# A change to a kernel

A Trainium2 kernel in Tile. Each change is traced through the code before it is run; then its result is given, and at the end why.

## The inputs

From the reference program:

~~~python
D_MODEL = 1024
BATCH = 1
SEQ = 1024
DEPTH = 2
DEC_BATCH = 1
DEC_SEQ = 32
PAST_LEN = 512
CHUNK = 64
Q_BLOCK = 128
N_MIXERS = 2
N_SSD = (DEPTH + 1) // 2
N_SB = DEPTH // 2
SSD_EXPAND = 2
D_INNER = SSD_EXPAND * D_MODEL
SSD_HEADDIM = 64
SSD_HEADS = D_INNER // SSD_HEADDIM
SSD_GROUPS = 8
SSD_HPG = SSD_HEADS // SSD_GROUPS
SSD_STATE = 128
SSD_CONV = 4
CONV_DIM = D_INNER + 2 * SSD_GROUPS * SSD_STATE
D_IN_PROJ = 2 * D_INNER + 2 * SSD_GROUPS * SSD_STATE + SSD_HEADS
SB_HEADS = 16
SB_HEADDIM = D_MODEL // SB_HEADS
SB_SCALE = 1.0 / math.sqrt(SB_HEADDIM)
D_FF = 4 * D_MODEL
EPS = 1e-6
kernel_name = 'hybrid_ssd_stickbreaking_stream_step'
_first_inputs = setup_inputs
_narrow_inputs = setup_inputs
~~~

The reference program's inputs, by name, type and shape:

~~~text
x_prompt: float32 [1, 1024, 1024]
x_sample: float32 [1, 32, 1024]
state_ssm: float32 [1, 1, 32, 64, 128]
state_conv: float32 [1, 1, 3, 4096]
cache_k: float32 [1, 1, 512, 16, 64]
cache_v: float32 [1, 1, 512, 16, 64]
norm_mix: float32 [2, 1024]
norm_mlp: float32 [2, 1024]
ssd_in_w: float32 [1, 1024, 6176]
ssd_conv_w: float32 [1, 4, 4096]
ssd_conv_b: float32 [1, 4096]
ssd_dt_bias: float32 [1, 32]
ssd_a_log: float32 [1, 32]
ssd_d: float32 [1, 32]
ssd_norm_w: float32 [1, 2048]
ssd_out_w: float32 [1, 2048, 1024]
sb_qkv_w: float32 [1, 1024, 3072]
sb_q_gain: float32 [1, 64]
sb_k_gain: float32 [1, 64]
sb_out_w: float32 [1, 1024, 1024]
mlp_up: float32 [2, 1024, 4096]
mlp_down: float32 [2, 4096, 1024]
~~~

## The kernel

This version passes the check below. Parts that the changes do not touch are left out, as marked.

~~~python
from contextlib import ExitStack
import concourse.bass as bass
import concourse.tile as tile
from concourse import mybir
from concourse._compat import with_exitstack
F32 = mybir.dt.float32
F32R = mybir.dt.float32r
BF16 = mybir.dt.bfloat16
AF = mybir.ActivationFunctionType
ALU = mybir.AluOpType
PSUM = bass.MemoryType.PSUM
D = 1024
SEQ = 1024
DEC = 32
T = SEQ + DEC
KD = D // 128
NG = 3
GW = T // NG
GRP = [slice(g * GW, (g + 1) * GW) for g in range(NG)]
EPS = 1e-6
PAST = 512
C_ONES = 0
C_BLK = 128
C_ID = 256
C_MASK = 384
C_NMIX = 512
C_NMLP = C_NMIX + 16
C_CW = C_NMLP + 16
C_CB = C_CW + 128
C_SC = C_CB + 32
C_DTB = C_SC + 96
C_AL = C_DTB + 1
C_DS = C_AL + 1
C_NW = C_DS + 16
C_QG = C_NW + 16
# ... lines 36 to 47 stand in the diff
    while j < m:
        side[j]()
        j += 1
def late(make, n):
    box = []
    def go(i):
        if i == 0:
            box.extend(make())
            assert len(box) == n, len(box)
        box[i]()
    return [lambda i=i: go(i) for i in range(n)]
@with_exitstack
def hybrid_step(ctx: ExitStack, tc: tile.TileContext, xt, cst, cbf, w_in, w_out, w_up0, w_dn0, w_qkv, w_o,
                w_up1, w_dn1, ssm0, ck, cv, y_o, pssm_o, sssm_o, conv_o, pk_o, v_o):
    nc = tc.nc
    ve, sc, gp, te = nc.vector, nc.scalar, nc.gpsimd, nc.tensor
    dma = nc.sync.dma_start
    cp = ctx.enter_context(tc.tile_pool(name="cp", bufs=1))
    ap = ctx.enter_context(tc.tile_pool(name="ap", bufs=1))
    wp = ctx.enter_context(tc.tile_pool(name="wp", bufs=2))
    hx = ctx.enter_context(tc.tile_pool(name="hx", bufs=1))
    dp = ctx.enter_context(tc.tile_pool(name="dp", bufs=1, space=bass.MemoryType.DRAM))
    cs = cp.tile([128, NC_COLS], F32, name="cs", tag="cs")
    cb16 = cp.tile([128, 320], BF16, name="cb16", tag="cb16")
    ident = cs[:, C_ID:C_ID + 128]
    ones = cs[:, C_ONES:C_ONES + 128]
    blk = cs[:, C_BLK:C_BLK + 128]
    def col(c, n=1):
        return cs[:, c:c + n]
    rstd = ap.tile([128, T], F32, name="rstd", tag="rstd")
    xg = {}
    def load_w(src, name, split=True):
        if isinstance(src, bass.AP):
            st = wp.tile([128, 1024], F32, name=f"ws_{name}", tag="ws", bufs=2)
            dma(st, src)
            if not split:
                return st
        else:
            st = src
        hi = wp.tile([128, 1024], F32R, name=f"wh_{name}", tag="wh", bufs=3)
        lo = wp.tile([128, 1024], F32R, name=f"wl_{name}", tag="wl", bufs=3)
# ... lines 89 to 95 stand in the diff
            box["w"] = w() if callable(w) else load_w(src, name)
            box["ps"] = [pp.tile([128, 512], F32, name=f"ps_{name}_{g}", tag=tag) for g in range(NG)]
        def kstep(k):
            if k == 0:
                start()
            wh, wl = box["w"]
            xh, xl = xs[k]
            c = k * (1024 // nk) + f0
            for i, (a, b) in enumerate(((wh, xh), (wh, xl), (wl, xh))):
                for g in range(NG):
                    te.matmul(box["ps"][g][:, :GW], a[:, c:c + 128], b[:, GRP[g]],
                              start=(k == 0 and i == 0), stop=(k == nk - 1 and i == 2))
            if k == nk - 1:
                if mid:
                    mid()
                for g in range(NG):
                    evac(g, box["ps"][g][:, :GW])
        def gstep(g, k0):
            if k0 == 0:
                if g == 0:
# ... lines 116 to 131 stand in the diff
            f()
    def xsplit(d, x, gain, name):
        h = ap.tile([128, T], F32R, name=f"xh_{name}", tag=f"xh{d}")
        l = ap.tile([128, T], F32R, name=f"xl_{name}", tag=f"xl{d}")
        if gain is None:
            sc.activation(h, x, AF.Copy)
            ve.tensor_tensor(l, x, h.bitcast(F32), op=ALU.subtract)
        else:
            sc.activation(h, x, AF.Copy, scale=gain)
            ve.scalar_tensor_tensor(l, x, gain, h.bitcast(F32), op0=ALU.mult, op1=ALU.subtract)
        xg[d] = (h, l)
# ... lines 143 to 148 stand in the diff
        ve.scalar_tensor_tensor(q, m, -0.5, q, op0=ALU.mult, op1=ALU.mult)
        ve.scalar_tensor_tensor(out, q, 1.5, out, op0=ALU.add, op1=ALU.mult)
    def colsum(pp, tag, lhs, x, name):
        out = []
        for g in range(NG):
            ps = pp.tile([128, 512], F32, name=f"ss_{name}{g}", tag=tag)
            te.matmul(ps[:, :GW], lhs, x[:, GRP[g]], start=True, stop=True)
            out.append(ps)
        return out
    class Norm:
        def __init__(self, gain_col, tp, name, tag="sq", bufs=2):
            self.tp, self.name, self.gain, self.tag, self.bufs = tp, name, gain_col, tag, bufs
            self.n = 0
        def scratch(self, name):
            return self.tp.tile([128, T], F32, name=f"{name}_{self.name}", tag=self.tag, bufs=self.bufs)
        def add(self, d, x, sq=None, add=None):
            xsplit(d, x, col(self.gain + d), f"{self.name}{d}")
            s = self.scratch(f"sq{d}") if self.n else rstd
            if sq is gp:
                gp.tensor_tensor(s, x, x, op=ALU.mult)
            else:
                sc.activation(s, x, AF.Square)
            if self.n:
                (add or (ve if self.n == KD - 1 else gp)).tensor_tensor(rstd, rstd, s, op=ALU.add)
            self.n += 1
        def finish(self, pp, tag="g"):
            newton(colsum(pp, tag, ones, rstd, self.name), D, rstd, self.scratch("m"), self.scratch("q"))
    def ssd_layer():
# ... lines 177 to 179 left out
        st = ExitStack()
        with st:
            sp = st.enter_context(tc.tile_pool(name="sp", bufs=1))
            qp = st.enter_context(tc.tile_pool(name="qp", bufs=2))
            first = ExitStack()
            pg = first.enter_context(tc.tile_pool(name="p0", bufs=8, space=PSUM))
# ... lines 186 to 190 left out
            nm = Norm(C_NMIX, qp, "n0", tag="cv")
            for d in range(KD):
                x = hx.tile([128, T], F32, name=f"x0_{d}", tag=f"h{d}")
                dma(x, xt[d])
                if d == 0:
                    dma(cs, cst)
                nm.add(d, x, gp if d % 2 else sc, ve)
            dma(cb16, cbf)
# ... lines 199 to 205 left out
            v, dt, u, s, s2, q, acs, rs = (P32(n) for n in ("dtv", "dt", "dtu", "dts", "dts2", "dtq", "acs", "rs"))
            ve.memset(v[:, 256:SW], 0.0)
            def dt_evac(g, ps):
                t0, t1 = g * GW, (g + 1) * GW
                for sg in range(5):
                    lo, hi = max(256 * sg, t0), min(256 * sg + 256, t1, T)
                    if lo < hi:
                        p0, c0 = (32 * sg, lo - 256 * sg) if sg < 4 else (0, lo - 768)
                        ve.tensor_tensor(v[p0:p0 + 32, c0:c0 + hi - lo], ps[96:128, lo - t0:hi - t0],
                                         rstd[96:128, lo:hi], op=ALU.mult)
            def dt_chain():
                na = qp.tile([128, 1], F32, name="na", tag="na", bufs=1)
                sc.activation(na, col(C_AL), AF.Exp)
                sc.activation(v, v, AF.Identity, bias=col(C_DTB))
                sc.activation(u, v, AF.Abs)
                sc.activation(u, u, AF.Exp, scale=-1.0)
# ... lines 222 to 266 left out
            def conv_tile(g, kind):
# ... lines 268 to 272 left out
                def evac(gi, ps):
# ... lines 274 to 286 left out
                    a = qp.tile([128, T + 6], F32, name=f"cv_{g}{kind}", tag="cv", bufs=2)
# ... lines 288 to 298 left out
            def z_tile(g, j):
                fi = 6 * g + 4 + j
                box = {}
                def slot():
                    if g == 7:
                        return hx.tile([128, T], F32, name=f"z_{g}{j}", tag=f"h{j}")
                    return qp.tile([128, T], F32, name=f"z_{g}{j}", tag=f"z{j}", bufs=1)
                def evac(gi, ps):
# ... lines 307 to 311 left out
                        t = qp.tile([128, T + 6], F32, name=f"zt_{g}{j}", tag="cv", bufs=2)
# ... lines 313 to 316 left out
            def scan_thunks(g):
                out = []
                box = {}
                def stage_a(c):
                    w = 128 if c < 8 else 32
                    tk = slice(128 * c, 128 * c + w)
                    B, C, x0, x1 = (slots[g, k] for k in ("B", "C", "x0", "x1"))
                    ab = qp.tile([128, 4, 128], F32, name=f"ab_{g}_{c}", tag="ab", bufs=3)
                    dma(ab[:, :, :w], acs_d[4 * g:4 * g + 4, tk].partition_broadcast(128))
                    A = pa.tile([128, 512], F32, name=f"pa_{g}_{c}", tag="pa", bufs=2)
                    te.matmul(A[0:w, 0:w], B[:, tk], C[:, tk], start=True, stop=True)
                    te.transpose(A[0:w, 128:256], x0[:, tk], ident)
                    te.transpose(A[0:w, 256:384], x1[:, tk], ident)
                    te.transpose(A[0:w, 384:512], B[:, tk], ident)
                    cbm = qp.tile([128, 128], F32, name=f"cbm_{g}_{c}", tag="cbm")
                    ve.tensor_tensor(cbm[0:w, :w], A[0:w, 0:w], cs[0:w, C_MASK:C_MASK + w], op=ALU.mult)
                    L = qp.tile([128, 4, 128], F32, name=f"L_{g}_{c}", tag="L")
                    for h in range(4):
                        ve.tensor_scalar(L[0:w, h, :w], ab[0:w, h, :w], naT[0:w, c, 4 * g + h:4 * g + h + 1], 0.0,
                                         op0=ALU.add, op1=ALU.min)
                    sc.activation(L[0:w, :, :w], L[0:w, :, :w], AF.Exp)
                    ve.tensor_tensor(L[0:w, :, :w], L[0:w, :, :w], cbm[0:w, None, :w].to_broadcast([w, 4, w]), op=ALU.mult)
                    xd = qp.tile([128, 2, 256], F32, name=f"xd_{g}_{c}", tag="xd")
                    xv = A[0:w, 128:384].rearrange("p (h d) -> p h d", d=64)
                    for i, src in enumerate((dtT, ddT)):
                        ve.tensor_tensor(xd[0:w, i, :].rearrange("p (h d) -> p h d", d=64), xv,
                                         src[0:w, c, 4 * g:4 * g + 4, None].to_broadcast([w, 4, 64]), op=ALU.mult)
                    bt = qp.tile([128, 128], F32, name=f"bt_{g}_{c}", tag="bt")
                    sc.activation(bt[0:w, :], A[0:w, 384:512], AF.Copy)
                    if c > 0:
                        sc.activation(ab[:, :, :w], ab[:, :, :w], AF.Exp)
                        gp.tensor_tensor(ab[:, :, :w], ab[:, :, :w],
                                         C[:, None, tk].to_broadcast([128, 4, w]), op=ALU.mult)
                    box[c] = (L, xd, bt, ab)
                def stage_b(c):
                    w = 128 if c < 8 else 32
                    tk = slice(128 * c, 128 * c + w)
                    L, xd, bt, ce = box.pop(c)
                    if c == 8:
                        h = qp.tile([128, 256], F32, name=f"h0_{g}", tag="hst", bufs=3)
                        dma(h, ssm0[g])
                    elif c == 0:
                        h = None
                    else:
                        h = box["h"]
                    Bp = pa.tile([128, 512], F32, name=f"pb_{g}_{c}", tag="pb", bufs=2)
                    te.matmul(Bp[:, 256:512], bt[0:w, :], xd[0:w, 1, :], start=True, stop=True)
                    for hd in range(4):
                        o = Bp[64 * (hd % 2):64 * (hd % 2) + 64, 128 * (hd // 2):128 * (hd // 2) + w]
                        te.matmul(o, xd[0:w, 0, 64 * hd:64 * hd + 64], L[0:w, hd, :w], start=True, stop=(h is None))
                        if h is not None:
                            te.matmul(o, h[:, 64 * hd:64 * hd + 64], ce[:, hd, :w], start=False, stop=True)
                    hn = qp.tile([128, 256], F32, name=f"h_{g}_{c}", tag="hst", bufs=3)
                    if h is None:
                        ve.tensor_copy(hn, Bp[:, 256:512])
                    else:
                        ht = qp.tile([128, 256], F32, name=f"ht_{g}_{c}", tag="ht", bufs=1)
                        gp.tensor_tensor(ht.rearrange("p (h d) -> p h d", d=64), h.rearrange("p (h d) -> p h d", d=64),
                                         een[:, 4 * g:4 * g + 4, c, None].to_broadcast([128, 4, 64]), op=ALU.mult)
                        ve.tensor_tensor(hn, ht, Bp[:, 256:512], op=ALU.add)
                    for j in range(2):
                        x = slots[g, f"x{j}"]
                        ve.scalar_tensor_tensor(x[:, tk], x[:, tk], col(C_DS + 2 * g + j), Bp[:, 128 * j:128 * j + w],
                                                op0=ALU.mult, op1=ALU.add)
                    box["h"] = hn
                    if c == 7:
                        dma(pssm_o[g], hn)
                    if c == 8:
                        dma(sssm_o[g], hn)
                for c in range(9):
                    out.append(lambda c=c: stage_a(c))
                    if c > 0:
                        out.append(lambda c=c: stage_b(c - 1))
                out.append(lambda: stage_b(8))
                return out
            def gate(g):
                ys = [slots[g, f"x{j}"] for j in range(2)]
                box = {}
                def scratch(n):
                    return qp.tile([128, T + 6], F32, name=f"{n}_{g}", tag="cv", bufs=2)[:, :T]
                def a():
                    box["s"] = [scratch(f"gs{j}") for j in range(2)]
                    for j in range(2):
                        gp.tensor_tensor(ys[j], ys[j], slots[g, f"z{j}"], op=ALU.mult)
                        sc.activation(box["s"][j], ys[j], AF.Square)
                    gp.tensor_tensor(box["s"][0], box["s"][0], box["s"][1], op=ALU.add)
                def b():
                    m = qp.tile([128, T], F32, name=f"gm_{g}", tag="gm", bufs=1)
                    newton(colsum(pa, "pb", ones, box["s"][0], f"g{g}"), 256, box["s"][1], m, box["s"][0])
                def c():
                    for j in range(2):
                        ve.scalar_tensor_tensor(ys[j], ys[j], col(C_NW + 2 * g + j), box["s"][1],
                                                op0=ALU.mult, op1=ALU.mult)
                        dma(yn_d[2 * g + j], ys[j])
                return [a, b, c]
            run(gemm(None, [xg[k] for k in range(KD)], pg, dt_evac, "dt", w=lambda: w48, mid=lambda: nm.finish(pg)))
            run(conv_tile(0, "B"))
            run(conv_tile(0, "C"))
            dt_chain()
            run(conv_tile(0, "x0"))
            run(conv_tile(0, "x1"))
            dt_tokens()
            first.close()
            pg = st.enter_context(tc.tile_pool(name="pg", bufs=4, space=PSUM, reuse_waits="tile"))
            pa = st.enter_context(tc.tile_pool(name="pa", bufs=2, space=PSUM, reuse_waits="tile"))
            for g in range(8):
                main, side = [], scan_thunks(g)
                gt = gate(g - 1) if g > 0 else []
                if g > 0:
                    main += z_tile(g - 1, 0) + z_tile(g - 1, 1)
                if g < 7:
                    for k in ("B", "C", "x0", "x1"):
                        main += gt[0:1] + conv_tile(g + 1, k)
# ... lines 430 to 436 stand in the diff
            X = load_x(xt, (2, 3, 4, 5, 0, 1, 6, 7))
            main = []
            for b in range(2):
                main += late(lambda b=b: down_block(w_out[b], load_o(yn_d, b, sp, lambda i: f"pre{i % 2}", 1), X, pg,
# ... lines 441 to 455 stand in the diff
            if j == 0:
                box["w"] = load_w(src[dpair], f"{name}_{dpair}")
            return box["w"]
        for dpair in range(4):
# ... lines 460 to 466 stand in the diff
    def mlp(X, w_up, w_dn, mp, pp, name, done):
        mids = {}
        def up(f):
            def evac(g, ps):
                if g == 0:
                    mids[f] = (mp.tile([128, T], F32R, name=f"mh_{name}{f}", tag="mh", bufs=6),
                               mp.tile([128, T], F32R, name=f"ml_{name}{f}", tag="ml", bufs=6))
                h, l = mids[f]
                v = mp.tile([128, GW], F32, name=f"v_{name}{f}{g}", tag="v", bufs=3)
                ve.scalar_tensor_tensor(v, ps, 0.0, rstd[:, GRP[g]], op0=ALU.max, op1=ALU.mult)
                sc.activation(h[:, GRP[g]], v, AF.Square)
                gp.tensor_tensor(v, v, v, op=ALU.mult)
                ve.tensor_tensor(l[:, GRP[g]], v, h[:, GRP[g]].bitcast(F32), op=ALU.subtract)
            run(gemm(w_up[f], [xg[k] for k in range(KD)], pp, evac, f"u{name}{f}"))
        for f in range(6):
            up(f)
        for b in range(8):
            run(down_block(w_dn[b], [mids[4 * b + i] for i in range(4)], X, pp, f"d{name}{b}",
# ... lines 485 to 559 stand in the diff
                r = slice(64 * h, 64 * h + 64)
# ... lines 561 to 567 stand in the diff
                        te.matmul(z[:, :nn], a[r, qb], b[r, kc], start=(t == 0), stop=(t == 2 and pc < nz - 1))
# ... lines 569 to 645 stand in the diff
        for d in range(KD):
            dma(X[d], src[d])
        return X
    def load_o(src, b, tp, tag, bufs=2, mids=False):
        xs = []
        for i in range(4):
            y = tp.tile([128, T], F32, name=f"yl_{tp.name}{b}{i}", tag=tag(i) if callable(tag) else tag, bufs=bufs)
            dma(y, src[4 * b + i])
            if mids:
                xs.append((tp.tile([128, T], F32R, name=f"yh_{tp.name}{b}{i}", tag="mh", bufs=6),
                           tp.tile([128, T], F32R, name=f"yo_{tp.name}{b}{i}", tag="ml", bufs=6)))
                sc.activation(xs[i][0], y, AF.Copy)
                ve.tensor_tensor(xs[i][1], y, xs[i][0].bitcast(F32), op=ALU.subtract)
            else:
                xsplit(4 * (b % 2) + i, y, None, f"y{b}{i}")
                xs.append(xg[4 * (b % 2) + i])
        return xs
# ... lines 663 to 670 stand in the diff
            run(down_block(w_out[b], load_o(yn_d, b, mp, "sq", mids=b == 3), X, pp, f"o{b}",
                           (lambda d: nm.add(d, X[d])) if b == 3 else None))
        nm.finish(pp)
        def done(d):
            dma(x_d[d], X[d])
            nm2.add(d, X[d])
# ... lines 677 to 685 stand in the diff
        mlp(X, w_up1, w_dn1, mp, pp, "b", lambda d: dma(y_o[d], X[d]))
def _layout(i):
    import ml_dtypes
    import numpy as np
    def tiles(w, kt, fw):
        k, f = w.shape
        a = w.reshape(k // (128 * kt), kt, 128, f // fw, fw).transpose(0, 3, 2, 1, 4)
        return np.ascontiguousarray(a.reshape(k // (128 * kt), f // fw, 128, kt * fw))
    def cols(v):
        return v.reshape(-1, 128).T
    a = {}
    x = np.concatenate([i["x_prompt"][0], i["x_sample"][0]], axis=0)
    a["xt"] = np.ascontiguousarray(x.T).reshape(KD, 128, T)
# ... lines 699 to 706 left out
    c[:, C_CW:C_CW + 128] = i["ssd_conv_w"][0].reshape(4, 32, 128).transpose(2, 1, 0).reshape(128, 128)
    c[:, C_CB:C_CB + 32] = cols(i["ssd_conv_b"])
    c[:, C_SC:C_SC + 96] = i["state_conv"][0, 0].reshape(3, 32, 128).transpose(2, 1, 0).reshape(128, 96)
# ... lines 710 to 713 left out
    c[:, C_QG] = np.tile(i["sb_q_gain"][0], 2)
    c[:, C_KG] = np.tile(i["sb_k_gain"][0], 2)
    a["cst"] = c
    b = np.zeros((128, 320), np.float32)
    b[:, 0:128] = np.eye(128)
    b[:, 128:256] = np.where(r[None] >= r[:, None], -1e30, 0.0)
    b[:64, 256:288] = np.where(r[None, :32] >= r[:64, None] % 32, -1e30, 0.0)
    a["cbf"] = b.astype(ml_dtypes.bfloat16)
    w = i["ssd_in_w"][0]
    f = []
    for g in range(8):
        for s in (4096 + 128 * g, 5120 + 128 * g, 2048 + 256 * g, 2176 + 256 * g, 256 * g, 256 * g + 128):
            f.append(w[:, s:s + 128])
# ... lines 727 to 733 stand in the diff
        a[f"w_up{l}"] = tiles(i["mlp_up"][l], 8, 128)[0]
        a[f"w_dn{l}"] = tiles(i["mlp_down"][l], 4, 256)
    a["ssm0"] = np.ascontiguousarray(i["state_ssm"][0, 0].reshape(8, 256, 128).transpose(0, 2, 1))
    a["ck"] = np.ascontiguousarray(i["cache_k"][0, 0].reshape(PAST, D).T).reshape(8, 128, PAST)
    a["cv"] = np.ascontiguousarray(i["cache_v"][0, 0].reshape(4, 128, 8, 128).transpose(2, 1, 0, 3))
    return a
_INS = ["xt", "cst", "cbf", "w_in", "w_out", "w_up0", "w_dn0", "w_qkv", "w_o", "w_up1", "w_dn1", "ssm0", "ck", "cv"]
_OUTS = {"y": (KD, 128, T), "pssm": (8, 128, 256), "sssm": (8, 128, 256), "conv": (128, 32, 6),
         "pk": (8, 128, T), "v": (8, 128, T)}
def kernel(**inputs):
# ... lines 744 to 749 left out
    for n in _INS:
        arrays[f"in_{n}"] = lay[n]
        args.append(nc.dram_tensor(f"in_{n}", lay[n].shape, mybir.dt.from_np(lay[n].dtype), kind="ExternalInput").ap())
    for n, s in _OUTS.items():
        args.append(nc.dram_tensor(f"out_{n}", s, F32, kind="ExternalOutput").ap())
# ... lines 755 to 758 left out
def _unlay(o):
    import numpy as np
    c = np.ascontiguousarray
    def tokens(a):
        return a.reshape(D, T).T
    y, k, v = tokens(o["y"]), tokens(o["pk"]), tokens(o["v"])
    conv = o["conv"].transpose(2, 1, 0).reshape(6, 4096)
    ps, ss = (c(o[n].transpose(0, 2, 1)).reshape(1, 1, 32, 64, 128) for n in ("pssm", "sssm"))
    heads = (1, 1, -1, 16, 64)
    return (c(y[None, :SEQ]), c(y[None, SEQ:]), ps, c(conv[None, None, 0:3]),
            c(k[:SEQ]).reshape(heads), c(v[:SEQ]).reshape(heads), ss, c(conv[None, None, 3:6]),
            c(k[SEQ:]).reshape(heads), c(v[SEQ:]).reshape(heads))
~~~

## The check

Each version is built for the chip and then run in the instruction-level simulator with its race detector on. The run must end, and the outputs must be finite and agree with the reference within bounds. A version can fail by a data race, a semaphore race, a deadlock, NaN or inf, wrong values, a read of memory that it has not written, or a refusal by the build. The simulator fills memory that was never written with NaN and refuses most reads of bytes that still belong to an earlier tile. Tile gives a tile its slot at its first write; tiles of one tag take their slots in the order in which the code first writes them, while other ready work may be reordered; a deadlock over slots is found when the kernel is built.

## Change 1, to the kernel above

~~~diff
--- before.py
+++ after.py
@@ -36,12 +36,12 @@
 C_KG = C_QG + 1
 C_HALF = C_KG + 1
 NC_COLS = C_HALF + 4
-def weave(main, side):
+def weave(main, side, lead=0):
     n, m = len(main), len(side)
     j = 0
     for i, f in enumerate(main):
         f()
-        want = (i + 1) * m // n
+        want = max(i + 1 - lead, 0) * m // (n - lead)
         while j < want:
             side[j]()
             j += 1
@@ -89,7 +89,7 @@
         sc.activation(hi, st, AF.Copy)
         ve.tensor_tensor(lo, st, hi.bitcast(F32), op=ALU.subtract)
         return hi, lo
-    def gemm(src, xs, pp, evac, name, f0=0, w=None, tag="g", gmajor=False, mid=None):
+    def gemm(src, xs, pp, evac, name, f0=0, w=None, tag="g", gmajor=False, mid=None, step=4):
         box = {}
         nk = len(xs)
         def start():
@@ -116,16 +116,16 @@
                     box["w"] = w() if callable(w) else load_w(src, name)
                 box["ps"] = pp.tile([128, 512], F32, name=f"ps_{name}_{g}", tag=tag)
             wh, wl = box["w"]
-            for k in range(k0, min(k0 + 4, nk)):
+            for k in range(k0, min(k0 + step, nk)):
                 xh, xl = xs[k]
                 c = k * (1024 // nk) + f0
                 for i, (a, b) in enumerate(((wh, xh), (wh, xl), (wl, xh))):
                     te.matmul(box["ps"][:, :GW], a[:, c:c + 128], b[:, GRP[g]],
                               start=(k == 0 and i == 0), stop=(k == nk - 1 and i == 2))
-            if k0 + 4 >= nk:
+            if k0 + step >= nk:
                 evac(g, box["ps"][:, :GW])
         if gmajor:
-            return [lambda g=g, k=k: gstep(g, k) for g in range(NG) for k in range(0, nk, 4)]
+            return [lambda g=g, k=k: gstep(g, k) for g in range(NG) for k in range(0, nk, step)]
         return [lambda k=k: kstep(k) for k in range(nk)]
     def run(thunks):
         for f in thunks:
@@ -143,6 +143,8 @@
     def newton(pss, n, out, m, q):
         for g, ps in enumerate(pss):
             ve.tensor_scalar(m[:, GRP[g]], ps[:, :GW], 1.0 / n, EPS, op0=ALU.mult, op1=ALU.add)
+        rsqrt(m, out, q)
+    def rsqrt(m, out, q):
         sc.activation(out, m, AF.Ln)
         sc.activation(out, out, AF.Exp, scale=-0.5)
         sc.activation(q, out, AF.Square)
@@ -430,7 +432,7 @@
                         gt = gt[1:]
                 else:
                     main += gt[0:1] + z_tile(7, 0) + gt[1:2] + z_tile(7, 1) + gt[2:3]
-                weave(main, side)
+                weave(main, side, 4)
             dma(conv_o, cvo)
             gt = gate(7)
             gt[0]()
@@ -441,15 +443,15 @@
                                                     f"o{b}", gmajor=True), 24)
             run(main[:5] + gt[1:2] + main[5:10] + gt[2:] + main[10:])
         return yn_d, X
-    def mlp_pools(st, name):
+    def mlp_pools(st, stp, name):
         mp = st.enter_context(tc.tile_pool(name=f"mp{name}", bufs=2, reuse_waits="tile"))
-        pp = st.enter_context(tc.tile_pool(name=f"pp{name}", bufs=8, space=PSUM, reuse_waits="tile"))
+        pp = stp.enter_context(tc.tile_pool(name=f"pp{name}", bufs=8, space=PSUM, reuse_waits="tile"))
         return mp, pp
     def accum(X, d):
         def f(g, ps):
             ve.tensor_tensor(X[d][:, GRP[g]], X[d][:, GRP[g]], ps, op=ALU.add)
         return f
-    def down_block(src, xs, X, pp, name, done=None, gmajor=False):
+    def down_block(src, xs, X, pp, name, done=None, gmajor=False, step=4):
         out = []
         box = {}
         def weights(dpair, j):
@@ -460,7 +462,7 @@
             for j in range(2):
                 d = 2 * dpair + j
                 out += gemm(None, xs, pp, accum(X, d), f"{name}_{d}", f0=128 * j,
-                            w=lambda dpair=dpair, j=j: weights(dpair, j), gmajor=gmajor)
+                            w=lambda dpair=dpair, j=j: weights(dpair, j), gmajor=gmajor, step=step)
                 if done:
                     out.append(lambda d=d: done(d))
         return out
@@ -485,75 +487,94 @@
                            done if b == 7 else None))
             for f in range(4 * b + 6, min(4 * b + 10, 32)):
                 up(f)
-    def attention(o_d, x_d, aa):
+    def attention(o_d, x_d, aa, pp, close_pp):
         at = aa.enter_context(tc.tile_pool(name="at", bufs=2, reuse_waits="tile"))
-        pg = aa.enter_context(tc.tile_pool(name="atg", bufs=2, space=PSUM, reuse_waits="tile"))
-        pz = aa.enter_context(tc.tile_pool(name="atz", bufs=3, space=PSUM, reuse_waits="tile"))
-        pw = aa.enter_context(tc.tile_pool(name="atw", bufs=2, space=PSUM, reuse_waits="tile"))
-        po = aa.enter_context(tc.tile_pool(name="ato", bufs=1, space=PSUM, reuse_waits="tile"))
+        pools = {}
         xs = [xg[k] for k in range(KD)]
         data = {}
-        def project(hp, j):
+        extras = []
+        done = [0]
+        def project(hp, j, first=False):
             box = {}
-            nm = f"{'qkv'[j]}{hp}"
+            nm = f"{'kqv'[j]}{hp}"
+            pt, tag = (pp, "g") if first else (pools["w"], "w")
             def evac(g, ps):
                 if g == 0:
                     box["r"] = at.tile([128, T], F32, name=f"raw_{nm}", tag="raw", bufs=3)
                 ve.tensor_tensor(box["r"][:, GRP[g]], ps, rstd[:, GRP[g]], op=ALU.mult)
                 if g == NG - 1:
-                    (finish_v if j == 2 else finish_qk)()
-            def finish_v():
+                    parts = vparts() if j == 2 else qkparts()
+                    if first:
+                        run(parts)
+                    else:
+                        parts[0]()
+                        extras.extend((done[0] + (3 if j == 2 else 6), f) for f in parts[1:])
+            def vparts():
                 r = box["r"]
-                dma(v_o[hp], r)
                 V = at.tile([128, 9, 128], F32, name=f"V_{hp}", tag="V", bufs=2)
-                for c0, n in ((0, 4), (4, 4), (8, 1)):
-                    ps = pw.tile([128, 4, 128], F32, name=f"vt_{hp}{c0}", tag="w")
+                data[hp, "V"] = V
+                def tr(c0, n):
+                    ps = pt.tile([128, 4, 128], F32, name=f"vt_{hp}{c0}", tag=tag)
                     w = 32 if c0 == 8 else 128
                     for c in range(c0, c0 + n):
                         te.transpose(ps[0:w, c - c0, :], r[:, 128 * c:128 * c + w], ident)
                     sc.activation(V[0:w, c0:c0 + n, :], ps[0:w, :n, :], AF.Copy)
-                data[hp, "V"] = V
-            def finish_qk():
+                    if c0 == 8:
+                        data[hp, "ready"] = True
+                return [lambda: dma(v_o[hp], r), lambda: tr(0, 4), lambda: tr(4, 4), lambda: tr(8, 1)]
+            def qkparts():
                 r = box["r"]
-                sq = at.tile([128, T], F32, name=f"sq_{nm}", tag="p", bufs=2)
+                sq = at.tile([128, T], F32, name=f"sq_{nm}", tag="sq", bufs=1)
                 m = at.tile([128, T], F32, name=f"hm_{nm}", tag="hm", bufs=1)
                 rs = at.tile([128, T], F32, name=f"rs_{nm}", tag="rs", bufs=1)
-                sc.activation(sq, r, AF.Square)
-                newton(colsum(pw, "w", blk, sq, nm), 64, rs, m, sq)
-                ve.scalar_tensor_tensor(r, r, col(C_QG if j == 0 else C_KG), rs, op0=ALU.mult, op1=ALU.mult)
-                h = hx.tile([128, SEQ], F32R, name=f"h_{nm}", tag=f"h{4 * (hp % 2) + 2 * j}")
-                l = hx.tile([128, SEQ], F32R, name=f"l_{nm}", tag=f"h{4 * (hp % 2) + 2 * j + 1}")
-                sc.activation(h, r[:, :SEQ], AF.Copy)
-                ve.tensor_tensor(l, r[:, :SEQ], h.bitcast(F32), op=ALU.subtract)
-                data[hp, j] = (h, l)
-                if j == 1:
-                    dma(pk_o[hp], r)
-                    ks = at.tile([128, DEC], F32, name=f"ks_{hp}", tag="ks", bufs=2)
-                    ve.tensor_copy(ks, r[:, SEQ:])
-                    data[hp, "ks"] = ks
-                else:
-                    qs = at.tile([128, 2 * DEC], F32, name=f"qs_{hp}", tag="qs", bufs=2)
-                    gp.memset(qs, 0.0)
-                    ve.tensor_copy(qs[0:64, 0:DEC], r[0:64, SEQ:])
-                    ve.tensor_copy(qs[64:128, DEC:], r[64:128, SEQ:])
-                    data[hp, "qs"] = qs
-            return gemm(w_qkv[3 * hp + j], xs, pg, evac, nm, gmajor=True)
-        def attend(hp):
-            box = {}
-            def stick(z, W, np_, nm):
-                p = at.tile([128, T], F32, name=f"p_{nm}", tag="p", bufs=2)
-                b = at.tile([128, T], F32, name=f"b_{nm}", tag="b", bufs=2)
-                c = 0
-                for ps, w in z:
-                    sc.activation(p[0:np_, c:c + w], ps[0:np_, :w], AF.Sigmoid, scale=-0.125)
-                    sc.activation(b[0:np_, c:c + w], ps[0:np_, :w], AF.Sigmoid, scale=0.125)
-                    c += w
-                ve.tensor_tensor_scan(p[0:np_, 1:W][:, ::-1], p[0:np_, 1:W][:, ::-1], p[0:np_, 1:W][:, ::-1], 1.0,
-                                      op0=ALU.mult, op1=ALU.bypass)
-                gp.tensor_tensor(b[0:np_, 0:W - 1], b[0:np_, 0:W - 1], p[0:np_, 1:W], op=ALU.mult)
-                return b
-            def stage_a(i, h):
-                (qh, ql), (kh, kl) = data[hp, 0], data[hp, 1]
+                def stat(g):
+                    ps = pt.tile([128, 512], F32, name=f"ss_{nm}{g}", tag=tag)
+                    te.matmul(ps[:, :GW], blk, sq[:, GRP[g]], start=True, stop=True)
+                    ve.tensor_scalar(m[:, GRP[g]], ps[:, :GW], 1.0 / 64, EPS, op0=ALU.mult, op1=ALU.add)
+                    if g == NG - 1:
+                        rest()
+                def rest():
+                    rsqrt(m, rs, sq)
+                    ve.scalar_tensor_tensor(r, r, col(C_KG if j == 0 else C_QG), rs, op0=ALU.mult, op1=ALU.mult)
+                    h = hx.tile([128, SEQ], F32R, name=f"h_{nm}", tag=f"h{4 * (hp % 2) + 2 * j}")
+                    l = hx.tile([128, SEQ], F32R, name=f"l_{nm}", tag=f"h{4 * (hp % 2) + 2 * j + 1}")
+                    sc.activation(h, r[:, :SEQ], AF.Copy)
+                    ve.tensor_tensor(l, r[:, :SEQ], h.bitcast(F32), op=ALU.subtract)
+                    data[hp, j] = (h, l)
+                    if j == 0:
+                        dma(pk_o[hp], r)
+                        ks = at.tile([128, DEC], F32, name=f"ks_{hp}", tag="ks", bufs=2)
+                        ve.tensor_copy(ks, r[:, SEQ:])
+                        data[hp, "ks"] = ks
+                    else:
+                        qs = at.tile([128, 2 * DEC], F32, name=f"qs_{hp}", tag="qs", bufs=2)
+                        gp.memset(qs, 0.0)
+                        ve.tensor_copy(qs[0:64, 0:DEC], r[0:64, SEQ:])
+                        ve.tensor_copy(qs[64:128, DEC:], r[64:128, SEQ:])
+                        data[hp, "qs"] = qs
+                return [lambda: sc.activation(sq, r, AF.Square)] + [lambda g=g: stat(g) for g in range(NG)]
+            return gemm(w_qkv[3 * hp + j], xs, pp if first else pools["g"], evac, nm, gmajor=not first, step=1)
+        def stick(z, W, np_, nm):
+            p = at.tile([128, SEQ], F32, name=f"p_{nm}", tag="p", bufs=2)
+            b = at.tile([128, SEQ], F32, name=f"b_{nm}", tag="b", bufs=3)
+            c = 0
+            for ps, w in z:
+                sc.activation(p[0:np_, c:c + w], ps[0:np_, :w], AF.Sigmoid, scale=-0.125)
+                sc.activation(b[0:np_, c:c + w], ps[0:np_, :w], AF.Sigmoid, scale=0.125)
+                c += w
+            ve.tensor_tensor_scan(p[0:np_, 1:W][:, ::-1], p[0:np_, 1:W][:, ::-1], p[0:np_, 1:W][:, ::-1], 1.0,
+                                  op0=ALU.mult, op1=ALU.bypass)
+            gp.tensor_tensor(b[0:np_, 0:W - 1], b[0:np_, 0:W - 1], p[0:np_, 1:W], op=ALU.mult)
+            return b
+        class Unit:
+            def __init__(self, hp, i, h):
+                self.hp, self.i, self.h = hp, i, h
+                self.cost = 0.375 * (i + 1) + 0.1
+                self.pieces = [(c0, min(4, i + 1 - c0)) for c0 in range(0, i + 1, 4)]
+                self.ps, self.wt = {}, {}
+            def scores(self):
+                hp, i, h = self.hp, self.i, self.h
+                (kh, kl), (qh, ql) = data[hp, 0], data[hp, 1]
                 W = 128 * (i + 1)
                 nz = 1 if W <= 512 else 2
                 n = W // nz
@@ -561,7 +582,7 @@
                 qb = slice(128 * i, 128 * i + 128)
                 zs = []
                 for pc in range(nz):
-                    z = pz.tile([128, 512], F32, name=f"z_{hp}{i}{h}{pc}", tag="z")
+                    z = pools["z"].tile([128, 512], F32, name=f"z_{hp}{i}{h}{pc}", tag="z")
                     nn = max(n, 256)
                     kc = slice(pc * n, pc * n + nn)
                     for t, (a, b) in enumerate(((qh, kh), (qh, kl), (ql, kh))):
@@ -569,77 +590,122 @@
                     if pc == nz - 1:
                         te.matmul(z[:, n - 128:n], cb16[:, 0:128], cb16[:, 128:256], start=False, stop=True)
                     zs.append((z, n))
-                box[i, h] = stick(zs, W, 128, f"{hp}{i}{h}")
-            def stage_b(i, h):
-                b = box.pop((i, h))
+                self.b = stick(zs, W, 128, f"{hp}{i}{h}")
+            def transposes(self, c0, n):
+                nm = f"{self.hp}{self.i}{self.h}{c0}"
+                ps = pools["w"].tile([128, 4, 128], F32, name=f"wt_{nm}", tag="w")
+                for c in range(n):
+                    te.transpose(ps[:, c, :], self.b[:, 128 * (c0 + c):128 * (c0 + c) + 128], ident)
+                wt = at.tile([128, 4, 128], F32, name=f"wts_{nm}", tag="wt", bufs=3)
+                if c0 == 0:
+                    sc.activation(wt[:, :n, :], ps[:, :n, :], AF.Copy)
+                else:
+                    ve.tensor_copy(wt[:, :n, :], ps[:, :n, :])
+                self.wt[c0] = wt
+            def products(self, c0, n):
+                hp, i, h = self.hp, self.i, self.h
                 V = data[hp, "V"]
-                if h == 0:
-                    box["o"] = po.tile([128, 512], F32, name=f"o_{hp}{i}", tag="o")
-                o = box["o"]
-                for c0 in range(0, i + 1, 4):
-                    n = min(4, i + 1 - c0)
-                    ps = pw.tile([128, 4, 128], F32, name=f"wt_{hp}{i}{h}{c0}", tag="w")
-                    for c in range(n):
-                        te.transpose(ps[:, c, :], b[:, 128 * (c0 + c):128 * (c0 + c) + 128], ident)
-                    wt = at.tile([128, 4, 128], F32, name=f"wts_{hp}{i}{h}{c0}", tag="wt", bufs=3)
-                    if c0 == 0:
-                        sc.activation(wt[:, :n, :], ps[:, :n, :], AF.Copy)
-                    else:
-                        ve.tensor_copy(wt[:, :n, :], ps[:, :n, :])
-                    for c in range(n):
-                        te.matmul(o[64 * h:64 * h + 64, :128], V[:, c0 + c, 64 * h:64 * h + 64], wt[:, c, :],
-                                  start=(c0 + c == 0), stop=(c0 + c == i))
-                if h == 1:
-                    sc.activation(data[hp, "O"][:, 128 * i:128 * i + 128], o[:, :128], AF.Copy)
-            def sample_a():
+                if h == 0 and c0 == 0:
+                    data[hp, "o"] = pools["o"].tile([128, 512], F32, name=f"o_{hp}{i}", tag="o")
+                o = data[hp, "o"]
+                for c in range(n):
+                    te.matmul(o[64 * h:64 * h + 64, :128], V[:, c0 + c, 64 * h:64 * h + 64], self.wt[c0][:, c, :],
+                              start=(c0 + c == 0), stop=(c0 + c == i))
+                if h == 1 and c0 + n == i + 1:
+                    O = data[hp, "O"]
+                    sc.activation(O[:, 128 * i:128 * i + 128], o[:, :128], AF.Copy)
+                    if i == 7:
+                        dma(o_d[hp], O)
+        class Sample:
+            cost = 4.0
+            pieces = [(0, 5)]
+            def __init__(self, hp):
+                self.hp = hp
+            def scores(self):
+                hp = self.hp
                 data[hp, "O"] = at.tile([128, T], F32, name=f"O_{hp}", tag="O", bufs=1)
                 k = at.tile([128, PAST], F32, name=f"ck_{hp}", tag="ck", bufs=1)
                 dma(k, ck[hp])
-                c = at.tile([128, 4, 128], F32, name=f"cv_{hp}", tag="cvs", bufs=1)
-                dma(c, cv[hp])
-                box["cv"] = c
-                z0 = pz.tile([128, 512], F32, name=f"zs_{hp}", tag="z")
-                z1 = pz.tile([128, 512], F32, name=f"zt_{hp}", tag="z")
+                self.cv = at.tile([128, 4, 128], F32, name=f"cv_{hp}", tag="cvs", bufs=1)
+                dma(self.cv, cv[hp])
+                z0 = pools["z"].tile([128, 512], F32, name=f"zs_{hp}", tag="z")
+                z1 = pools["z"].tile([128, 512], F32, name=f"zt_{hp}", tag="z")
                 qs = data[hp, "qs"]
                 te.matmul(z0[0:64, :PAST], qs, k, start=True, stop=True)
                 te.matmul(z1[0:64, :DEC], qs, data[hp, "ks"], start=True, stop=False)
                 te.matmul(z1[0:64, :DEC], cb16[:, 0:64], cb16[:, 256:288], start=False, stop=True)
-                box["s"] = stick([(z0, PAST), (z1, DEC)], PAST + DEC, 64, f"s{hp}")
-            def sample_b():
-                b = box.pop("s")
-                ps = pw.tile([128, 8, 64], F32, name=f"wt_s{hp}", tag="w")
+                self.b = stick([(z0, PAST), (z1, DEC)], PAST + DEC, 64, f"s{hp}")
+            def transposes(self, c0, n):
+                hp = self.hp
+                ps = pools["w"].tile([128, 8, 64], F32, name=f"wt_s{hp}", tag="w")
                 for c in range(5):
                     w = 128 if c < 4 else DEC
-                    te.transpose(ps[0:w, c, :], b[0:64, 128 * c:128 * c + w], ident[0:64, 0:64])
-                wt = at.tile([128, 5, 64], F32, name=f"wts_s{hp}", tag="wt", bufs=3)
-                sc.activation(wt[:, 0:4, :], ps[:, 0:4, :], AF.Copy)
-                sc.activation(wt[0:DEC, 4, :], ps[0:DEC, 4, :], AF.Copy)
-                o = po.tile([128, 512], F32, name=f"o_s{hp}", tag="o")
+                    te.transpose(ps[0:w, c, :], self.b[0:64, 128 * c:128 * c + w], ident[0:64, 0:64])
+                self.wt = at.tile([128, 5, 64], F32, name=f"wts_s{hp}", tag="wt", bufs=3)
+                sc.activation(self.wt[:, 0:4, :], ps[:, 0:4, :], AF.Copy)
+                sc.activation(self.wt[0:DEC, 4, :], ps[0:DEC, 4, :], AF.Copy)
+            def products(self, c0, n):
+                hp, wt = self.hp, self.wt
+                o = pools["o"].tile([128, 512], F32, name=f"o_s{hp}", tag="o")
                 for c in range(4):
-                    te.matmul(o[:, :64], box["cv"][:, c, :], wt[:, c, :], start=(c == 0), stop=False)
+                    te.matmul(o[:, :64], self.cv[:, c, :], wt[:, c, :], start=(c == 0), stop=False)
                 te.matmul(o[:, :64], data[hp, "V"][0:DEC, 8, :], wt[0:DEC, 4, :], start=False, stop=True)
                 O = data[hp, "O"]
                 for h in range(2):
                     r = slice(64 * h, 64 * h + 64)
                     sc.activation(O[r, SEQ:], o[r, DEC * h:DEC * h + DEC], AF.Copy)
-            units = [(sample_a, sample_b)]
-            for i in range(8):
-                for h in range(2):
-                    units.append((lambda i=i, h=h: stage_a(i, h), lambda i=i, h=h: stage_b(i, h)))
-            out = []
-            for n, (a, _) in enumerate(units):
-                out.append(a)
-                if n:
-                    out.append(units[n - 1][1])
-            out.append(units[-1][1])
-            out.append(lambda: dma(o_d[hp], data[hp, "O"]))
-            return out
         for j in range(3):
-            run(project(0, j))
-        for hp in range(7):
-            weave(project(hp + 1, 0) + project(hp + 1, 1) + project(hp + 1, 2), attend(hp))
-        X = load_x(x_d, range(8))
-        weave(down_block(w_o[0], load_o(o_d, 0, at, "raw", 3), X, pg, "p0", gmajor=True), attend(7))
+            run(project(0, j, True))
+        close_pp()
+        for n, b in (("g", 2), ("z", 3), ("w", 2), ("o", 1)):
+            pools[n] = aa.enter_context(tc.tile_pool(name=f"at{n}", bufs=b, space=PSUM, reuse_waits="tile"))
+        units = []
+        for hp in range(8):
+            units += [Sample(hp)] + [Unit(hp, i, h) for i in range(8) for h in range(2)]
+        per = len(units) // 8
+        STEP = 0.447
+        X = []
+        def fill(steps, n):
+            for _ in range(min(n, len(steps))):
+                while extras and extras[0][0] <= done[0]:
+                    extras.pop(0)[1]()
+                    if steps:
+                        steps.pop(0)()
+                        done[0] += 1
+                if steps:
+                    steps.pop(0)()
+                    done[0] += 1
+        with tc.manual_schedule(engines={mybir.EngineType.PE}):
+            units[0].scores()
+            units[1].scores()
+            for hp in range(8):
+                mine = units[per * hp:per * hp + per]
+                if hp < 7:
+                    steps = project(hp + 1, 0) + project(hp + 1, 1) + project(hp + 1, 2)
+                else:
+                    X += load_x(x_d, range(8))
+                    steps = down_block(w_o[0], load_o(o_d, 0, at, "raw", 3), X, pools["g"], "p0", gmajor=True, step=1)
+                all_steps, given, spent = 72 if hp < 7 else 48, 0, 0.0
+                total = sum(u.cost for u in mine) + STEP * all_steps
+                for n, u in enumerate(mine):
+                    if per * hp + n + 2 < len(units):
+                        units[per * hp + n + 2].scores()
+                    spent += u.cost
+                    want = round((total * (n + 1) / per - spent) / STEP)
+                    k = max(0, min(want, all_steps) - given)
+                    given += k
+                    tail = min(k, 2 * len(u.pieces))
+                    fill(steps, k - tail)
+                    for pc in u.pieces:
+                        u.transposes(*pc)
+                    for pc in u.pieces:
+                        fill(steps, 2 if tail else 0)
+                        while (u.hp, "ready") not in data:
+                            extras.pop(0)[1]()
+                        u.products(*pc)
+                fill(steps, len(steps))
+            for _, f in extras:
+                f()
         return X
     def load_x(src, order):
         X = [hx.tile([128, T], F32, name=f"X_{src.tensor.name}{d}", tag=f"h{order[d]}") for d in range(KD)]
@@ -663,8 +729,9 @@
     yn_d, X = ssd_layer()
     x_d = dp.tile([KD, 128, T], F32, name="x_d", tag="x_d")
     o_d = dp.tile([KD, 128, T], F32, name="o_d", tag="o_d")
+    stp = ExitStack()
     with ExitStack() as st:
-        mp, pp = mlp_pools(st, "a")
+        mp, pp = mlp_pools(st, stp, "a")
         nm = Norm(C_NMLP, mp, "n1")
         nm2 = Norm(C_NMIX + 8, mp, "n2")
         for b in range(2, 4):
@@ -677,9 +744,9 @@
         mlp(X, w_up0, w_dn0, mp, pp, "a", done)
         nm2.finish(pp)
     with ExitStack() as st:
-        X = attention(o_d, x_d, st)
+        X = attention(o_d, x_d, st, pp, stp.close)
     with ExitStack() as st:
-        mp, pp = mlp_pools(st, "b")
+        mp, pp = mlp_pools(st, st, "b")
         nm = Norm(C_NMLP + 8, mp, "n3")
         run(down_block(w_o[1], load_o(o_d, 1, mp, "sq", mids=True), X, pp, "p1", lambda d: nm.add(d, X[d])))
         nm.finish(pp)
@@ -727,7 +794,7 @@
     f.append(w[:, 6048:6176])
     a["w_in"] = tiles(np.concatenate(f, axis=1), 8, 128)[0]
     a["w_out"] = tiles(i["ssd_out_w"][0], 4, 256)
-    qkv = i["sb_qkv_w"][0].reshape(D, 3, 8, 128).transpose(0, 2, 1, 3).reshape(D, 3 * D)
+    qkv = i["sb_qkv_w"][0].reshape(D, 3, 8, 128)[:, [1, 0, 2]].transpose(0, 2, 1, 3).reshape(D, 3 * D)
     a["w_qkv"] = tiles(qkv, 8, 128)[0]
     a["w_o"] = tiles(i["sb_out_w"][0], 4, 256)
     for l in range(2):
~~~

### Trace

1. Hunks in order.
 - `weave` gains `lead`.
 - `gemm` gains `step`, the number of k slices per `gstep` thunk.
 - `newton` is split, with its tail in `rsqrt`.
 - The scan weave uses lead 4.
 - `mlp_pools` puts the PSUM pool on a second stack.
 - `down_block` passes `step`.
 - `attention` is rewritten. The projection order becomes k, q, v. A thunk queue `extras` and the classes `Unit` and `Sample` are added. PSUM tags are g (2), z (3), w (2), o (1), and SBUF tags are sq (1), p (2), b (3). All of it sits under `manual_schedule` for PE.
 - Stack `stp` keeps `pp` open until `close_pp`.
 - `_layout` permutes qkv by `[1, 0, 2]`.

2. `weave` with lead 4. `side` holds 9 `stage_a` and 9 `stage_b`, so m = 18. For i < 4, want is 0. On the last trip it is (n-4)*18//(n-4) = 18, so nothing is dropped. The order inside `main` and inside `side` is kept; each scan thunk merely comes later in `main` or stays at the same place. The slot lines for B, C, x0 and x1 are left out and are not judged.

3. k/q order. The host axis becomes k, q, v. `data[hp, 0]` is k with `C_KG`, `pk_o` and `ks`; `data[hp, 1]` is q with `C_QG` and `qs`. `(kh, kl), (qh, ql) = data[hp, 0], data[hp, 1]` matches this. The values agree.

4. Space during attention, in bytes per partition.
 - cs 3360, cb16 640, rstd 4224, xh/xl 16*4224 = 67584, ws/wh/wl 8*4096 = 32768, h0..h7 8*4224 = 33792. Sum 142368.
 - `at`: raw 12672, V 9216, sq+hm+rs 12672, ks+qs 768, p 8192, b 12288, wt 6144, O 4224, ck+cvs 4096. Sum 70272.
 - The total is 212640 against about 212,800, which leaves under 200 bytes on the printed tags. PSUM is 2+3+2+1 = 8 banks after `close_pp()`.

5. Are `qs`, `ks`, k and q of hp+1 ready for the lookahead? `Sample(hp+1).scores()` is emitted at n = 15. For hp < 7 the total is 4 + 28.6 + 0.447*72 = 64.784. At n = 14, want = (57.16-26.4)/0.447, or 69. The q extras carry base+47+6 = base+53, so `rest()` has run by then. The V extras carry base+74 and are popped by `while (u.hp, "ready") not in data`. No name is missing at its first read.

6. Tags z, b and p with PE in written order. `scores` of unit n+2 needs the b slot of unit n-1. That unit's transposes were emitted earlier, so b with 3 slots does not block. A z slot frees on sigmoids that rest on earlier PE work only, so it does not block either.

7. hp = 7. `X += load_x(x_d, range(8))` writes X[0..3] to h0..h3 (k and q of hp 6, fully read) and X[4..7] to h4..h7. Those four slots hold k and q of hp 7, by `tag=f"h{4 * (hp % 2) + 2 * j}"`, and `hx` has bufs=1. The DMA into X[4] must therefore wait for the last read of `kh` of hp 7. That read is in `scores` of unit 16, emitted at the start of trip n = 14.

8. Which fill steps need X[4]? `down_block(..., gmajor=True, step=1)` with nk = 4 gives 3*4 = 12 thunks per d, 96 in all. Thunks 0..47 serve d = 0..3. Thunk 48 first writes the g tile of d = 4, group 0; thunk 52 that of group 1; thunk 56 that of group 2. The evacuation `ve.tensor_tensor(X[d]..., X[d]..., ps)` for d = 4 needs X[4]. Tag g has two slots, so thunk 56 cannot start until group 0 of d = 4 is evacuated. The question is whether thunk 56 is emitted before trip 14. The cap `all_steps = 48` bounds `given`, but not necessarily what `fill` runs.

9. Count for hp 7. total = 4 + 28.6 + 0.447*48 = 54.056, or 3.17976 per trip.
 - n=0: want -2, k=0. The V extras are popped by the ready loop without steps, which leaves `extras` empty.
 - n=1..8: wants are 4, 10, 15, 21, 25, 29, 33, 37. At n=8, (28.6179-12.3)/0.447 = 36.505, which rounds to 37. Each unit has one piece and k >= 2, so `fill(steps, k - tail)` plus one `fill(steps, 2)` runs exactly k. Run so far: 37.
 - n=9 (i=4, two pieces): want 39, k=2, tail = min(2, 4) = 2. `fill(steps, 0)`, then `fill(steps, 2 if tail else 0)` twice, runs 4 steps. Run: 41.
 - n=10: want 42, k=3, runs 4. Run: 45.
 - n=11: want 44, k=2, runs 4. Run: 49.
 - n=12: want 46, k=2, runs 4. Run: 53.
 - n=13: want 47 (20.842/0.447 = 46.6), k=1, tail=1, runs 4. Run: 57.

10. So thunks 0..56 are emitted before trip 14, thunk 56 included. The chain is as follows. On PE, thunk 56 waits for a g slot. Both slots hold d = 4 groups 0 and 1. Their DVE adds wait for the DMA into X[4], and that DMA waits for slot h4, held by `kh` of hp 7. Its last reader, `scores` of unit 16, is later on PE than thunk 56. `manual_schedule(engines={mybir.EngineType.PE})` covers this whole loop, so PE is not reordered around the block. Reordering on DVE or sync cannot help, as their work is not ready.

11. Did the old form have the same cycle? It also loaded X before `attend(7)`, but PE had no manual order. The scheduler could place ready score matmuls ahead of blocked down-projection matmuls. That freedom is gone here.

12. Remaining places. `raw` with 3 bufs agrees between `project` and `load_o`. p and b are SEQ wide and W is at most 1024. For the samples, W is 544 and the fifth transpose reads columns 512..543. The matmul accumulation flags on `o` keep their form. `pp` closes after `at` opens, but they are in different memories, and the pool rules for that order are not printed.

13. Weighing. The values are right and the printed space fits narrowly. The slot cycle of step 10 does not hang on timing: it follows from thunk counts fixed at build. The thin point is the rounding at n=8, which comes out at 37, and the reading of `manual_schedule` as strict written order on PE. The forecast is a deadlock over the g and h4 slots, met when the kernel is scheduled.

Verdict before the run: it deadlocks (chance of passing: 13 in 100).

### Result

The version deadlocked.

~~~text
DeadlockException: Deadlock detected!
Tile X_x_d_86424_21663 (needed by I-21671, InstDMACopy from kernel.py::713) is waiting for a slot of tag 'h4' of pool 'hx' (bufs=1); all of that tag's slots are held by h_k7_21100.
Tile X_x_d_86425_21664 (needed by I-21672, InstDMACopy from kernel.py::713) is waiting for a slot of tag 'h5' of pool 'hx' (bufs=1); all of that tag's slots are held by l_k7_21101.
Tile X_x_d_86426_21665 (needed by I-21673, InstDMACopy from kernel.py::713) is waiting for a slot of tag 'h6' of pool 'hx' (bufs=1); all of that tag's slots are held by h_q7_21328.
Tile X_x_d_86427_21666 (needed by I-21674, InstDMACopy from kernel.py::713) is waiting for a slot of tag 'h7' of pool 'hx' (bufs=1); all of that tag's slots are held by l_q7_21329.
Tile wh_p1_1_22677 (needed by I-22679, InstActivation from kernel.py::89) is waiting for a slot of tag 'wh' of pool 'wp' (bufs=3); all of that tag's slots are held by wh_p0_2_22198, wh_p0_3_22449, wh_p1_0_22575.
Tile ws_p1_3_22883 (needed by I-22884, InstDMACopy from kernel.py::82) is waiting for a slot of tag 'ws' of pool 'wp' (bufs=2); all of that tag's slots are held by ws_p1_1_22675, ws_p1_2_22779.
Tile ps_p0_4_2_22303 (needed by I-22304, InstMatmult from kernel.py::123) is waiting for a slot of tag 'g' of pool 'atg' (bufs=2); all of that tag's slots are held by ps_p0_4_0_22202, ps_p0_4_1_22251.
If the tiles on a line above must be live at the same time, raise bufs= for their tag or give some of them another tag.
  line 822, in kernel: with tile.TileContext(nc) as tc:
~~~

## Trying a fix

Step 10 found this cycle: `ps_p0_4_2` is thunk 56, refused tag `g`; `X_x_d_86424` waits for `h4`, held by `h_k7`. As step 9 counts, `fill(steps, 2 if tail else 0)` spends two per piece although `tail` may be less; the pieces must share `tail`.

~~~diff
--- before.py
+++ after.py
@@ -700,5 +700,6 @@
                         u.transposes(*pc)
                     for pc in u.pieces:
-                        fill(steps, 2 if tail else 0)
+                        fill(steps, min(tail, 2))
+                        tail -= min(tail, 2)
                         while (u.hp, "ready") not in data:
                             extras.pop(0)[1]()
~~~

Trips 0 to 13 of hp 7 now run 47 steps, and `all_steps` stops them at 48, so thunk 48 follows the last `scores` of hp 7. For hp below 7, 69 fill iterations precede trip 15, past the q extras at base+53, so no name goes missing. Space is unchanged. The remaining risk is a later fault in code that the deadlock kept from running, such as a race or wrong values. Chance of passing: 86 in 100.

The patched version passed the check.

The pass confirms that sharing `tail` among the pieces breaks the cycle, and the check finds no second fault behind it; the patched version was not run on a chip. The patch cures the fault. It gives up the two-thunk filler before some products. "69 fill iterations" is wrong: 69 are asked for, but six extras take a thunk each, so 66 exhaust all 72. `fill` still leaves those six out of `given`.

## Why change 1 failed

The rule comes from the code and the message: in a fixed engine order, an instruction must not wait for a slot that is freed only by later work on that engine. The old kernel also wove d = 4 ahead of the last scores; the scheduler's freedom to reorder PE likely protected it.

On a chip. The build stops while the instructions are being ordered, so no program exists and nothing reaches a chip.

The trace in hindsight. The forecast was right. Steps 9 and 10 decided it, and both hold: the count past the 48 cap recounts, and the message names the tile and the two holders that step 10 expected.

The deadlock bears out the strict PE order that step 13 called a thin point. The patched version passed with the same tiles and tags, so the few bytes left in step 4 suffice. Step 11's account of the old form rests on how the scheduler reorders, which no run isolates. The scan slots of step 2 rested on left-out lines; the patched version keeps that weave and passes. Step 1 is too wide where it puts all of `attention` under `manual_schedule`: `run(project(0, j, True))` and `close_pp()` stand before the `with`. The loop that step 10 needs does lie inside it.

To carry over. When interleaved work moves under a manual engine order, count the thunks actually issued, not the budget variable, where a per-piece minimum can exceed it. Check that no instruction on that engine waits, directly or through other slots and engines, for a slot that only later work on the same engine frees.
